# A change to a kernel

A Trainium2 kernel in Tile. Each change is traced through the code before it is run; then its result is given, and at the end why.

## The inputs

From the reference program:

~~~python
D_MODEL = 1024
BATCH = 1
SEQ = 128
DEPTH = 2
DEC_BATCH = 1
DEC_SEQ = 1024
PAST_LEN = 256
GRID_W = 64
N_EVEN = (DEPTH + 1) // 2
N_ODD = DEPTH // 2
HALF = D_MODEL // 2
S5_P = 16
S5_G = HALF // S5_P
S5_N = 64
S5_DT_MIN = 0.001
S5_DT_MAX = 0.1
DA_DK = 64
DA_DV = 2 * DA_DK
DA_HEADS = HALF // DA_DV
ROPE_THETA = 10000.0
ROPE_F = DA_DK // 4
Q_BLOCK = 128
SC_WIDTH = 3
LRU_WIDTH = HALF
LRU_BLOCKS = 8
LRU_BS = LRU_WIDTH // LRU_BLOCKS
LRU_CONV = 4
LRU_C = 8.0
D_FF = 2816
FFN_CONV = 3
AB_IN = 4 * HALF
CD_IN = 3 * HALF + 2 * LRU_WIDTH
EPS = 1e-6
kernel_name = "hybrid_s5_diffattn_shortconv_rglru_dit_step"
~~~

The reference program's inputs, by name, type and shape:

~~~text
x_prompt: float32 [1, 128, 1024]
x_sample: float32 [1, 1024, 1024]
cache_attn_k: float32 [1, 1, 256, 4, 2, 64]
cache_attn_v: float32 [1, 1, 256, 4, 128]
state_s5: float32 [1, 1, 2, 2, 32, 64]
state_rglru: float32 [1, 1, 2, 512]
c: float32 [1, 1024]
c_ctx: float32 [1024]
w_mod: float32 [2, 1024, 6144]
b_mod: float32 [2, 6144]
norm_g: float32 [2, 4, 1024]
w_in_ab: float32 [1, 1024, 2048]
w_out_ab: float32 [1, 1024, 1024]
s5_lam_re: float32 [1, 2, 32, 64]
s5_lam_im: float32 [1, 2, 32, 64]
s5_log_dt: float32 [1, 2, 32]
s5_b: float32 [1, 2, 2, 32, 64, 16]
s5_c: float32 [1, 2, 2, 32, 16, 64]
s5_d: float32 [1, 512]
s5_w_glu: float32 [1, 512, 512]
s5_b_glu: float32 [1, 512]
da_lam: float32 [1, 4, 64]
da_g: float32 [1, 128]
w_in_cd: float32 [1, 1024, 2560]
w_out_cd: float32 [1, 1024, 1024]
sc_conv_w: float32 [1, 3, 512]
lru_conv_w: float32 [1, 4, 512]
lru_conv_b: float32 [1, 512]
lru_w_a: float32 [1, 2, 8, 64, 64]
lru_b_a: float32 [1, 2, 512]
lru_w_x: float32 [1, 2, 8, 64, 64]
lru_b_x: float32 [1, 2, 512]
lru_lam: float32 [1, 2, 512]
ffn_w_up: float32 [2, 1024, 5632]
ffn_conv_w: float32 [2, 3, 5632]
ffn_conv_b: float32 [2, 5632]
ffn_w_down: float32 [2, 2816, 1024]
~~~

## The kernel

This version passes the check below. Parts that the changes do not touch are left out, as marked.

~~~python
import itertools
import math
from contextlib import ExitStack
import numpy as np
import concourse.bass as bass
import concourse.tile as tile
from concourse import mybir
F32 = mybir.dt.float32
F32R = mybir.dt.float32r
AF = mybir.ActivationFunctionType
OP = mybir.AluOpType
AX = mybir.AxisListType
PSUM = bass.MemoryType.PSUM
DRAM = bass.MemoryType.DRAM
T = 1152
# ... lines 16 to 44 left out
class K:
# ... lines 46 to 54 left out
    def nm(self, s="t"):
        self._n += 1
        return f"{s}_{self._n}"
# ... lines 58 to 61 left out
    def const(self, shape, name, dt=F32):
        return self.cst.tile(list(shape), dt, name=name)
# ... lines 64 to 66 left out
    def mm3(self, ps, xs, ys, first=True, last=True):
# ... lines 68 to 83 left out
    def split_w(self, src, shape, eng=None):
        raw = self.wr.tile(shape, F32, tag="wr", name=self.nm("wr"))
        i = self.nc.sync.dma_start(raw, src)
        if self.lastw is not None:
            self.behind(i, self.lastw)
            self.lastw = None
        self.wdma.append(i)
        return self.split(raw, shape, eng)
    def wcol(self, w, c0):
        return self.split_w(w[:, c0:c0 + 128].rearrange("(k p) c -> p k c", p=128), [128, 8, 128])
    def setup(self):
        nc, a = self.nc, self.a
        self.misc = self.const([128, 290], "misc")
        nc.sync.dma_start(self.misc, a["c_misc"])
        self.id = self.misc[:, 0:128]
        self.eye16 = self.misc[0:16, 128:144]
        self.sgn = self.misc[:, 144:145]
        self.rmask = self.misc[:, 146:290]
        self.mhalf = self.const([128, 1], "mhalf")
        nc.vector.memset(self.mhalf, -0.5)
        self.ones = self.const([128, 1], "ones")
        nc.vector.memset(self.ones, 1.0)
        self.epsc = self.const([128, 1], "epsc")
        nc.vector.memset(self.epsc, EPS)
        self.sel = []
        for v in range(2):
            s = self.const([128, 128], f"sel{v}", F32R)
            nc.vector.memset(f(s), 0.0)
            nc.vector.memset(f(s[:, v:v + 1]), 1.0)
            self.sel.append(s)
    def rstd(self, ss, n, name="rs"):
        nc = self.nc
        p, m = ss.shape
        v = self.sm([128, m], name + "v")
        nc.gpsimd.tensor_scalar(v[:p], ss, 1.0 / n, EPS, op0=OP.mult, op1=OP.add)
        r = self.sm([128, m], name)
        mh = self.mhalf[:p] if m == 1 else self.mhalf[:p].to_broadcast([p, m])
        nc.gpsimd.tensor_tensor(r[:p], v[:p], mh, op=OP.pow)
        return r[:p]
    def silu_cols(self, psp, tmp):
        nc, a = self.nc, self.a
        raw = tmp.tile([16, 128], F32, name="craw")
        nc.sync.dma_start(raw[0:8], a["c"].rearrange("o (k p) -> (o k) p", p=128))
        nc.sync.dma_start(raw[8:16], a["c_ctx"].rearrange("(k p) -> k p", p=128))
        act = tmp.tile([16, 128], F32, name="cact")
        nc.scalar.activation(act, raw, AF.Silu)
        ps = psp.tile([128, 16], F32, tag="pt", name="silps")
        nc.tensor.transpose(ps, act, self.id[0:16, 0:16])
        self.sil = self.const([128, 16], "sil")
        nc.vector.tensor_copy(self.sil, ps)
    GROW = {1: 0, 2: 1, 4: 2, 5: 3}
    def finish_row(self, ps, l, j, h0, w, rowp, tag):
        nc, a = self.nc, self.a
        bufs = {"bufs": 2} if tag == "V" else {}
        bm = rowp.tile([2, w], F32, tag=tag, name=self.nm("bm"), **bufs)
        nc.scalar.dma_start(bm, a["b_mod"][l:l + 1, j * D + h0:j * D + h0 + w].to_broadcast([2, w]))
        r = bm
        nc.vector.tensor_tensor(r, ps, bm, op=OP.add)
        if j in self.GROW:
            g = self.GROW[j]
            gm = rowp.tile([2, w], F32, tag=tag, name=self.nm("gm"), **bufs)
            nc.scalar.dma_start(gm, a["norm_g"][l, g:g + 1, h0:h0 + w].to_broadcast([2, w]))
            add = 1.0 if j in (1, 4) else 0.0
            nc.vector.scalar_tensor_tensor(r, r, add, gm, op0=OP.add, op1=OP.mult)
        nc.scalar.dma_start(self.rows(l, j)[:, h0:h0 + w], r)
    def rows(self, l, j):
        return self.scratch(f"rows{l}{j}", [2, D])
    def mod_pe(self, l, js, psp, rowp, tag):
        nc, a = self.nc, self.a
        for j in js:
            for h in range(2):
                ps = psp.tile([2, 512], F32, tag="ps", name=self.nm("mps"))
                for q in range(4):
                    wt = self.wr.tile([128, 2, 512], F32, tag="wr", name=self.nm("wm"))
                    nc.sync.dma_start(wt, a["w_mod"][l, q * 256:(q + 1) * 256, j * D + h * 512:j * D + h * 512 + 512]
                                      .rearrange("(k p) c -> p k c", p=128))
                    for i in range(2):
                        k = q * 2 + i
                        nc.tensor.matmul(ps, self.sil[:, k:16:8], wt[:, i], start=k == 0, stop=k == 7)
                    if q == 3:
                        self.finish_row(ps, l, j, h * 512, 512, rowp, tag)
                    yield
    def mod_cols(self, l, js, pool, ptag, psp, tag, bufs):
        nc = self.nc
        out = []
        for j in js:
            r = pool.tile([16, 128], F32, tag=ptag, name=self.nm("mcr"))
            nc.scalar.dma_start(r, self.rows(l, j).rearrange("v (k p) -> (v k) p", p=128))
            ps = psp.tile([128, 16], F32, tag=tag, bufs=bufs, name=self.nm("mcp"))
            nc.tensor.transpose(ps, r, self.id[0:16, 0:16])
            c = self.const([128, 2, 8], f"mc{l}{j}")
            nc.vector.tensor_copy(c.rearrange("p v k -> p (v k)"), ps)
            out.append(c)
        return out
    def mod_dve(self, l, j, h0, w, pool, psp, pstag, rowp, tag):
        nc, a = self.nc, self.a
        acc = [pool.tile([128, w], F32, tag="macc", bufs=2, name=self.nm("macc")) for _ in range(2)]
        for k in range(8):
            wt = pool.tile([128, w], F32, tag="mw", bufs=3, name=self.nm("mw"))
            nc.sync.dma_start(wt, a["w_mod"][l, k * 128:(k + 1) * 128, j * D + h0:j * D + h0 + w])
            for v in range(2):
                s = self.sil[:, v * 8 + k:v * 8 + k + 1]
                if k == 0:
                    nc.vector.tensor_scalar(acc[v], wt, s, None, op0=OP.mult)
                else:
                    nc.vector.scalar_tensor_tensor(acc[v], wt, s, acc[v], op0=OP.mult, op1=OP.add)
        ps = psp.tile([128, w], F32, tag=pstag, name=self.nm("mps"))
        for v in range(2):
            hi = pool.tile([128, w], F32R, tag="mw", bufs=3, name=self.nm("mhi"))
            nc.scalar.activation(hi, acc[v], AF.Copy)
            lo = pool.tile([128, w], F32R, tag="mw", bufs=3, name=self.nm("mlo"))
            nc.vector.tensor_tensor(lo, acc[v], f(hi), op=OP.subtract)
            nc.tensor.matmul(ps, self.sel[v], hi, start=v == 0, stop=False)
            nc.tensor.matmul(ps, self.sel[v], lo, start=False, stop=v == 1)
        self.finish_row(ps[0:2], l, j, h0, w, rowp, tag)
    def table(self, pool, tag, l, j, v, c0=0, w=D):
        nc = self.nc
        t = pool.tile([128, w], F32, tag=tag, name=self.nm(f"tab{l}{j}{v}_"))
        nc.scalar.dma_start(t, self.rows(l, j)[v:v + 1, c0:c0 + w].to_broadcast([128, w]))
        return t
    def sumsq(self, y, junk, n=""):
        nc = self.nc
        w = D // len(y)
        ss = self.sm([128, len(y)], "ss" + n)
        for i, p in enumerate(y):
            nc.scalar.activation(junk[:, i * w:i * w + w], p, AF.Square, accum_out=ss[:, i:i + 1])
# ... lines 210 to 214 left out
    def post(self, x, y, tmp, ga):
        nc = self.nc
        w = D // len(y)
        rs = self.rstd(self.sumsq(y, tmp if self.junk is None else self.junk), D)
# ... lines 219 to 222 left out
    def pre(self, t, x, tmp, cols, hh, hl):
        nc = self.nc
        sc, sh = (c[:, int(t == 8)] for c in cols)
# ... lines 226 to 228 left out
        for q in range(2):
            ps = self.pt.tile([128, 4, 128], F32, tag="pt", name=self.nm("tps"))
            h = self.cv.tile([128, 4, 128], F32, tag="cv", name=self.nm("h"))
            for i in range(4):
                b = q * 4 + i
                nc.tensor.transpose(ps[:, i], tmp[:, b * 128:(b + 1) * 128], self.id)
            for i in range(4):
                b = q * 4 + i
                nc.scalar.activation(h[:, i], ps[:, i], AF.Identity, scale=sc[:, b:b + 1], bias=sh[:, b:b + 1])
            hv = hh[:, q * 4:q * 4 + 4, ts]
            nc.vector.tensor_copy(hv, h)
            nc.gpsimd.tensor_tensor(hl[:, q * 4:q * 4 + 4, ts], h, f(hv), op=OP.subtract)
    def xsrc(self, t):
        return self.a["x_sample"][0, t * 128:(t + 1) * 128, :] if t < 8 else self.a["x_prompt"][0]
    def proj(self, W, hh, hl, psp, tag, ch, use):
        wh, wl = W
        for i0, i1 in ch:
            ps = psp.tile([128, 512], F32, tag=tag, name=self.nm("pps"))
            o = ps[:, :i1 - i0]
            self.mm3(o, [(wh[:, k, :], wl[:, k, :]) for k in range(8)],
                     [(hh[:, k, i0:i1], hl[:, k, i0:i1]) for k in range(8)])
            use(o, i0, i1)
    def tp(self, shape):
        n = int(np.prod(shape[1:]))
        if self.tpt is None or self.tpo + n > self.STn:
            self.tpt = self.ST.tile([128, self.STn], F32, tag=self.STt, name=self.nm("tp"))
# ... lines 255 to 260 left out
    def tt(self, a, b, op, out=None, eng=None):
        if out is None:
# ... lines 263 to 267 left out
    def add(self, a, b, out=None):
# ... lines 269 to 271 left out
    def ts(self, a, s0, s1=None, op0=OP.mult, op1=OP.add, out=None):
        if out is None:
            out = self.tp(a.shape)
        if s1 is None:
# ... lines 276 to 316 left out
    def s5_params(self, psp):
        nc, a = self.nc, self.a
        C = lambda shape, name: self.s5c.tile(list(shape), F32, name=name)
        def cols(dst, src, rows=32):
            ps = psp.tile([128, rows], F32, tag="p5", bufs=2, name=self.nm("cps"))
            nc.tensor.transpose(ps, src, self.id[:rows, :rows])
# ... lines 323 to 332 left out
        cols(lr, rl)
        cols(li, ri)
        cols(ld, rdb)
# ... lines 336 to 351 left out
        sh = self.tp([128, 32])
        nc.scalar.activation(sh, ang, AF.Sin, scale=0.5)
        cm = self.ts(self.mul(sh, sh), -2.0)
# ... lines 355 to 379 left out
        for _ in range(3):
            r, i = (self.tp([128, 32]) for _ in range(2))
# ... lines 382 to 403 left out
        self.h0 = C([128, 2, 32], "h0")
        for x in range(2):
# ... lines 406 to 408 left out
            cols(self.h0[:, x], st)
        er, ei = self.Lr[:, 0], self.Li[:, 0]
        for m in range(1, 7):
            r, i = (self.tp([128, 32]) for _ in range(2))
# ... lines 413 to 416 left out
        nc.vector.tensor_copy(self.ini, self.h0)
        t0, t1, t2, t3 = (self.tp([128, 32]) for _ in range(4))
        for t, p, q in ((t0, er, 0), (t1, ei, 1), (t2, er, 1), (t3, ei, 0)):
            nc.vector.tensor_tensor(t[lo], p[lo], self.h0[lo, q], op=OP.mult)
# ... lines 421 to 426 left out
        ps = psp.tile([16, 32], F32, tag="p5", bufs=2, name="dps")
        nc.tensor.transpose(ps, dr, self.id[:32, :32])
        nc.vector.tensor_copy(self.Dc, ps)
        self.fs = C([128, 2, 32], "fs")
    def s5_prep(self, b, psp):
# ... lines 432 to 438 left out
        E = [L([128, G_, 144], "E") for _ in range(2)]
        G.memset(E[0][:, :, 0:1], 1.0)
        G.memset(E[1][:, :, 0:1], 0.0)
        for m in range(7):
# ... lines 443 to 445 left out
            e0, e1 = E[0][:, :, 0:n], E[1][:, :, 0:n]
            for o, x0, x1, op in ((0, lr, li, OP.subtract), (1, li, lr, OP.add)):
                t0, t1 = Q("et", [128, G_, n]), Q("et", [128, G_, n])
                G.tensor_tensor(t0, e0, x0, op=OP.mult)
                G.tensor_tensor(t1, e1, x1, op=OP.mult)
# ... lines 451 to 453 left out
        if b % 2 == 0:
# ... lines 455 to 463 left out
            for x in range(2):
                nc.tensor.transpose(cps[:, x], craw[:, x].rearrange("q d n -> q (d n)"), self.id)
# ... lines 466 to 485 left out
        kp = [psp.tile([16, 4, 128], F32, tag="p5", bufs=2, name=self.nm("kps")) for _ in range(2)]
# ... lines 487 to 508 left out
        for r, x1, op in ((0, 1, OP.subtract), (1, 0, OP.add)):
# ... lines 510 to 514 left out
            for g in range(4):
                nc.tensor.transpose(ps[:, g], ba[:, g].rearrange("q i p -> q (i p)"), self.id)
            nc.scalar.activation(W[:, :, r], ps, AF.Copy)
        return ca, M, W, E
    def s5_main(self, b, tabs, psp):
# ... lines 520 to 524 left out
        S = lambda shape, n: self.ST.tile(list(shape), F32, tag="S", name=self.nm(n))
# ... lines 526 to 528 left out
        R = S([128, G_, 144], "R")
        for g in range(G_):
            nc.scalar.activation(R[:, g], self.rmask, AF.Copy, scale=self.rho[:, g0 + g:g0 + g + 1])
        x = [S([128, G_, 144], "x") for _ in range(4)]
        for q0, q1 in ((0, 2), (2, 4)):
            n = q1 - q0
            zp = [psp.tile([128, 2, 144], F32, tag="z", bufs=3, name=self.nm("zps")) for _ in range(2)]
# ... lines 536 to 547 left out
        for r, xi in ((1, x[2]), (0, x[0])):
            V.tensor_tensor(xi[up, :, 0], xi[up, :, 0], self.rin[up, r, g0:g0 + G_], op=OP.add)
            V.tensor_tensor(xi[lo, :, 127], xi[lo, :, 127], self.rin[lo, r, g0:g0 + G_], op=OP.add)
            X = S([128, 578], "X")
# ... lines 552 to 564 left out
        for e0, e1, op in ((E[0], E[1], OP.subtract), (E[1], E[0], OP.add)):
            y0, y1 = (S([128, G_, 144], "s") for _ in range(2))
            G.tensor_tensor(y1, v1, e1, op=OP.mult)
            V.tensor_tensor(y0, v0, e0, op=OP.mult)
# ... lines 569 to 584 left out
    def s5_final(self, psp):
        nc = self.nc
        V = nc.vector
        fin = self.ST.tile([128, 2, 32], F32, tag="S", name="fin")
        t = self.ST.tile([128, 4, 32], F32, tag="S", name="fint4")
# ... lines 590 to 595 left out
        ps = psp.tile([64, 128], F32, tag="p5", bufs=2, name="finps")
        nc.tensor.transpose(ps, fin.rearrange("q x g -> q (x g)"), self.id)
        ft = self.ST.tile([64, 128], F32, tag="S", name="fint")
# ... lines 599 to 602 left out
    def glu(self, gp, pin):
# ... lines 604 to 617 left out
        def split(i):
            if i < 16:
                h, l = G[i] = tile("g", NG, F32R), tile("g", NG, F32R)
                pin(nc.scalar.activation(v(h), Y[i], AF.Copy))
                pin((nc.vector if i >= NG // 2 else nc.gpsimd).tensor_tensor(v(l), Y[i], f(v(h)), op=OP.subtract))
# ... lines 623 to 627 left out
        def weight(i, eng):
            hi, lo = (x[:, i // 4 * 256:i // 4 * 256 + 256] for x in W[i % 4])
            pin(nc.scalar.activation(hi, raws[i], AF.Copy))
            pin(eng.tensor_tensor(lo, raws[i], f(hi), op=OP.subtract))
            raw(i + NS)
        raws, W = [], []
        for i in range(4):
            W.append([gp.tile([128, 512], F32R, tag="w", bufs=8, name=self.nm("gw")) for _ in "hl"])
        for i in range(NS):
            raw(i)
        for i in range(NY):
            load(i)
        bg = self.const([128, 4], "bglu")
        nc.sync.dma_start(bg, a["s5_b_glu"][0].rearrange("(m p) -> p m", p=128))
        yield
        for i in range(4):
            weight(i, nc.gpsimd)
            yield
        for i in range(NG // 2):
            split(i)
            yield
        for i in range(4, 8):
            weight(i, nc.vector if i > 4 else nc.gpsimd)
            if i != 5:
                yield
        psp = self.psG
        self.sigs = []
        for q in range(4):
            for m in range(4):
                ps = psp.tile([128, 288], F32, tag="z", name=self.nm("gps"))
                ms = slice(m * 128, m * 128 + 128)
                n = 0
                for k in range(4):
                    (wh, wl), (yh, yl) = W[k], G[q * 4 + k]
                    for x, y in ((wh, yh), (wh, yl), (wl, yh)):
                        pin(nc.tensor.matmul(ps, x[:, ms], y, start=n == 0, stop=n == 11))
                        n += 1
                if m == 3:
                    for i in (5, 6, 7):
                        split(q * 4 + i)
                sg = tile("s", NS)
                self.sigs.append(pin(nc.scalar.activation(sg, ps, AF.Sigmoid, bias=bg[:, m:m + 1])))
                pin(nc.vector.tensor_tensor(v(sg), Y[q * 4 + m], v(sg), op=OP.mult))
                load(q * 4 + m + NY)
                nc.sync.dma_start(y0[m][:, q * 288:q * 288 + 288], sg)
                if m == 0 and q:
                    split(q * 4 + 4)
                yield
    def norm0(self, hh, hl, xt, psp):
        nc = self.nc
        for t in range(NT):
            x = self.xr.tile([128, D], F32, tag="x", name=self.nm("x"))
            nc.scalar.dma_start(x, self.xsrc(t))
            j = self.xr.tile([128, D], F32, tag="j", bufs=1, name=self.nm("xj"))
            ss = self.sm([128, 1], "ss")
            nc.scalar.activation(j, x, AF.Square, accum_out=ss)
            rs = self.rstd(ss, D)
            nc.vector.tensor_scalar(x, x, rs, None, op0=OP.mult)
            for q in range(2):
                ps = psp.tile([128, 4, 128], F32, tag="z", bufs=3, name=self.nm("tps"))
                for i in range(4):
                    b = q * 4 + i
                    nc.tensor.transpose(ps[:, i, :], x[:, b * 128:(b + 1) * 128], self.id)
                nc.scalar.activation(xt[:, q * 4:q * 4 + 4, t * 128:(t + 1) * 128], ps, AF.Copy)
        sc, sh = self.mod_cols(0, (1, 0), self.ST, "S", psp, "z", 3)
        for i0, i1 in CH:
            for k in range(8):
                for v, s, e in ((0, i0, min(i1, TS)), (1, max(i0, TS), i1)):
                    if s < e:
                        nc.scalar.activation(xt[:, k, s:e], xt[:, k, s:e], AF.Identity, scale=sc[:, v, k:k + 1], bias=sh[:, v, k:k + 1])
                nc.vector.tensor_copy(hh[:, k, i0:i1], xt[:, k, i0:i1])
                (nc.gpsimd if k % 3 == 2 else nc.vector).tensor_tensor(
                    hl[:, k, i0:i1], xt[:, k, i0:i1], f(hh[:, k, i0:i1]), op=OP.subtract)
    def phase_a(self):
        nc, a = self.nc, self.a
        with ExitStack() as ctx:
            P = lambda name, bufs, **kw: ctx.enter_context(self.P(name, bufs, **kw))
            self.small = P("smalla", 4)
            big = P("biga", 2)
            self.wr = P("wr", 4)
            self.w = P("w", 2)
            self.whi = P("whi", 2)
            self.s5c = P("s5c", 1)
            psp = P("psa", 3, space=PSUM)
            hh = big.tile([128, 8, T], F32R, tag="big", name="hh")
            hl = big.tile([128, 8, T], F32R, tag="big", name="hl")
            with ExitStack() as tctx:
                PT = lambda name, bufs, **kw: tctx.enter_context(self.P(name, bufs, **kw))
                xt = PT("xT", 1).tile([128, 8, T], F32, name="xT")
                self.xr = PT("xr", 4)
                self.ST, self.STt, self.STn = PT("tpp", 10), "S", 576
                self.tpt = None
                for _ in self.mod_pe(0, (1, 0), psp, self.ST, "S"):
                    pass
                self.norm0(hh, hl, xt, psp)
                self.lam(psp)
                self.s5_params(psp)
            self.QT = P("QT", 3)
            QT = self.QT
            w = a["w_in_ab"][0]
            def block(b):
                us = self.scratch(f"us{b}", [128, 8, 144])
                uj = QT.tile([128, 8, 144], F32, tag="Q", name=self.nm("uj"))
                W = self.wcol(w, b * 128)
                def use(ps, i0, i1):
                    nc.scalar.activation(uj[:, :, i0 // 8:i1 // 8], ps.rearrange("p (c j) -> p j c", j=8), AF.Copy)
                self.proj(W, hh, hl, psp, "ps", CH, use)
                nc.sync.dma_start(us, uj)
                u = QT.tile([128, 8, 144], F32, tag="U", bufs=2, name=self.nm("u"))
                for j in range(8):
                    nc.sync.dma_start(u[j * 16:j * 16 + 16], us[:, j].rearrange("(g p) c -> p g c", p=16))
                self.U[b] = u
            self.U = {}
            with ExitStack() as tctx:
                PT = lambda name, bufs, **kw: tctx.enter_context(self.P(name, bufs, **kw))
                self.SL = PT("SL", 6)
                self.SP = PT("SP", 1)
                self.ST = PT("ST", 5)
                self.SC = PT("SC", 1)
                block(0)
                block(1)
                tabs = {0: self.s5_prep(0, psp)}
                for b in range(8):
                    if b < 7:
                        tabs[b + 1] = self.s5_prep(b + 1, psp)
                    with self.tc.high_priority(offset=160):
                        self.s5_main(b, tabs.pop(b), psp)
                    if b in (0, 2):
                        block(b // 2 + 2)
                self.s5_final(psp)
            self.qkv_v(hh, hl, psp)
            self.ctx_kv(psp)
            self.qkv_qk(hh, hl, psp, self.mod_pe(0, (2, 4, 3), psp, QT, "V"))
    KS = TS + 256 + 128
    def put_k(self, h, xs, src, k0, k1):
        d = self.scratch(f"kh{h}", [2, 2, 2, 64, self.KS])
        for m in range(2):
            for i, x in enumerate(xs):
                self.nc.sync.dma_start(d[m, x, :, :, k0:k1].rearrange("r p k -> p r k"),
                                       src[m * 64:m * 64 + 64, i, None, :].to_broadcast([64, 2, k1 - k0]))
    def ctx_kv(self, psp):
        nc, a = self.nc, self.a
        QT = self.QT
        vh = self.scratch("vh", [2, self.KS, 512])
        ck = QT.tile([128, 2, 512], F32, tag="Q", name="ck")
        nc.sync.dma_start(ck, a["cache_attn_k"][0, 0].rearrange("(b t) h m d -> t b (h m d)", t=128))
        for h in range(4):
            ps = psp.tile([128, 2, 128], F32, tag="ps", name=self.nm("ckps"))
            for b in range(2):
                nc.tensor.transpose(ps[:, b], ck[:, b, h * 128:h * 128 + 128], self.id)
            o = QT.tile([128, 2, 256], F32, tag="V", bufs=2, name=self.nm("cko"))
            pv = ps.rearrange("p b t -> p (b t)")
            nc.scalar.activation(o[:, 0].bitcast(F32R), pv, AF.Copy)
            nc.vector.tensor_tensor(o[:, 1], pv, o[:, 0], op=OP.subtract)
            self.put_k(h, (0, 1), o, 0, 256)
        cv = QT.tile([128, 2, 512], F32, tag="Q", name="cv")
        nc.sync.dma_start(cv, a["cache_attn_v"][0, 0].rearrange("(b t) h e -> t b (h e)", t=128))
        ch = QT.tile([128, 2, 512], F32, tag="Q", name="cvh")
        nc.scalar.activation(ch.bitcast(F32R), cv, AF.Copy)
        nc.vector.tensor_tensor(cv, cv, ch, op=OP.subtract)
        for x, y in ((0, ch), (1, cv)):
            nc.sync.dma_start(vh[x, 0:256].rearrange("(b t) e -> t b e", t=128), y)
    def qkv_v(self, hh, hl, psp):
        nc, a = self.nc, self.a
        QT = self.QT
        w = a["w_in_ab"][0]
        vh = self.scratch("vh", [2, self.KS, 512])
        for q in range(2):
            c0 = 1536 + q * 256
            cs = slice(q * 256, q * 256 + 256)
            W = [self.split_w(w[k * 512:(k + 1) * 512, c0:c0 + 256].rearrange("(k p) c -> p k c", p=128), [128, 4, 256])
                 for k in range(2)]
            for t in range(NT):
                ps = psp.tile([128, 512], F32, tag="ps", name=self.nm("vps"))
                ts = slice(t * 128, t * 128 + 128)
                self.mm3(ps[:, :256], [(hh[:, k, ts], hl[:, k, ts]) for k in range(8)],
# ... lines 804 to 813 left out
    def qkv_qk(self, hh, hl, psp, fill):
# ... lines 815 to 821 left out
        for h in range(4):
            for nme, off in (("k", 1024), ("q", 512)):
                W = self.wcol(w, off + h * 128)
                for _ in range(3):
                    next(fill)
# ... lines 827 to 829 left out
                self.proj(W, hh, hl, psp, "ps", CH, use)
                if nme == "k":
                    tp = psp.tile([128, 128], F32, tag="ps", name=self.nm("nkps"))
                    nc.tensor.transpose(tp, r[:, TS:T], self.id)
# ... lines 834 to 849 left out
        assert next(fill, 0) == 0
    def lam(self, psp):
# ... lines 852 to 860 left out
        self.nlam = self.const([128, 1], "nlam")
# ... lines 862 to 864 left out
        self.dag = self.const([128, 1], "dag")
        nc.scalar.dma_start(self.dag, a["da_g"][0].rearrange("(p o) -> p o", o=1))
        nc.vector.tensor_scalar(self.dag, self.dag, 1.0 - self.lam_init, None, op0=OP.mult)
    def attn(self):
# ... lines 869 to 871 left out
        with ExitStack() as ctx:
# ... lines 873 to 879 left out
            hctx = [ctx.enter_context(ExitStack()) for _ in range(3)]
# ... lines 881 to 887 left out
            def prep(h, part):
# ... lines 889 to 899 left out
                pin(nc.gpsimd.dma_start(o, i))
                heads[h, part] = x
            last = {}
            def pin(i):
                p = last.get(i.ins.engine)
                if p is not None:
                    self.behind(i, p)
                last[i.ins.engine] = i
                return i
            class Unit:
                pass
            units = []
            for h in range(4):
                for i in range(8):
                    units.append((h, i * 128, 0, 1280, i // 2, i % 2))
                units.append((h, TS, 1280, 128, 4, 0))
            heads, us = {}, []
            for t in units:
                u = Unit()
                u.h, u.q0, u.k0, u.n, u.c, u.i = t
                u.A, u.e, u.su, u.nb, u.tp, u.wf = {}, {}, {}, {}, {}, {}
                us.append(u)
            s0 = [self.sm([128, NT], "s0") for _ in range(4)]
            o2, done, todo = {}, [], []
            groups = lambda u: range(0, u.n // 128, 4)
            def S(u, m):
                A = u.A[m] = psA.tile([128, 1536], F32, tag="A", name=self.nm("sA"))
                for c in range(0, u.n, 512):
                    w = min(512, u.n - c)
                    for j in range(2):
                        pin(nc.tensor.matmul(A[:, c:c + w], heads[u.h, 2][:, m, u.q0:u.q0 + 128], heads[u.h, m][:, j, u.k0 + c:u.k0 + c + w],
                                             start=j == 0, stop=j == 1))
            def M(u, m):
                u.nb[m] = self.sm([128, 1], "nb")
                pin(nc.vector.tensor_reduce(u.nb[m], u.A[m][:, :u.n], axis=AX.X, op=OP.min))
            def E(u, m):
                u.e[m] = ep.tile([128, 1280], F32, tag=f"e{m}", name=self.nm("e"))
                u.su[m] = s0[u.h][:, u.q0 // 128:u.q0 // 128 + 1] if m == 0 else self.sm([128, 1], "su")
                pin(nc.scalar.activation(u.e[m][:, :u.n], u.A[m][:, :u.n], AF.Exp, bias=u.nb[m], scale=-1.0, accum_out=u.su[m]))
            def C(u, i):
                if i == 0:
                    u.ra = self.sm([128, 1], "ra")
                    pin(nc.vector.reciprocal(u.ra, u.su[1]))
                elif i == 1:
                    pin(nc.vector.scalar_tensor_tensor(u.ra, u.ra, u.su[0], self.nlam, op0=OP.mult, op1=OP.mult))
                else:
                    e0, e1 = u.e[0][:, :u.n], u.e[1][:, :u.n]
                    pin(nc.vector.scalar_tensor_tensor(e0, e1, u.ra, e0, op0=OP.mult, op1=OP.add))
            def T_(u, b):
                if b == 0:
                    u.w = us[us.index(u) - 1].w if u.i else [wt.tile([128, 10, 256], F32R, tag=f"w{x}", name=self.nm("w" + x)) for x in "hl"]
                if b not in groups(u):
                    return
                k = min(4, u.n // 128 - b)
                u.tp[b] = psT.tile([128, 4, 128], F32, tag="tp", name=self.nm("wtp"))
                for j in range(k):
                    pin(nc.tensor.transpose(u.tp[b][:, j], u.e[0][:, (b + j) * 128:(b + j + 1) * 128], self.id))
            def W_(u, b):
                if b in groups(u):
                    k = min(4, u.n // 128 - b)
                    u.wf[b] = osb.tile([128, 4, 128], F32, tag="wf", bufs=5, name=self.nm("wf"))
                    pin(nc.scalar.activation(u.wf[b][:, :k], u.tp[b][:, :k], AF.Copy))
            def H(u, b, act):
                if b in groups(u):
                    k = min(4, u.n // 128 - b)
                    vh, vl = (x[:, b:b + k, u.i * 128:u.i * 128 + 128] for x in u.w)
                    if act:
                        pin(nc.scalar.activation(vh, u.wf[b][:, :k], AF.Copy))
                    else:
                        pin(nc.vector.tensor_copy(vh, u.wf[b][:, :k]))
                    late = u in us[-2:]
                    pin((nc.vector if late else nc.gpsimd).tensor_tensor(vl, u.wf[b][:, :k], f(vh), op=OP.subtract))
            def sums(u, sp):
                for j, b in enumerate(u.qb):
                    pin(nc.tensor.matmul(sp[:, j:j + 1], o2[u.h][:, b * 128:b * 128 + 128], self.ones, start=True, stop=True))
            def mean(u, sp):
                e = s0[u.h][:, u.qb[0]:u.qb[-1] + 1]
                pin(nc.vector.scalar_tensor_tensor(e, e, EPS, e, op0=OP.mult, op1=OP.mult))
                pin(nc.vector.scalar_tensor_tensor(e, sp[:, :len(u.qb)], 1.0 / 128, e, op0=OP.mult, op1=OP.add))
            def root(h, b0, b1):
                r = s0[h][:, b0:b1]
                pin(nc.gpsimd.tensor_tensor(r, r, self.mhalf.to_broadcast([128, b1 - b0]), op=OP.pow))
            def rows(h, pt):
                rt = osb.tile([NT, 128], F32, tag="rt", bufs=1, name=self.nm("rt"))
                pin(nc.scalar.activation(rt, pt, AF.Copy))
                nc.sync.dma_start(self.scratch("rs", [4, NT, 128])[h], rt)
            def V(u):
                kbs, vb = (1, 10) if u.c == 4 else (10, 0)
                p = [u] if u.c == 4 else [us[us.index(u) - 1], u]
                u.qb = [x.q0 // 128 for x in p]
                w = len(p) * 128
                op = psO.tile([128, 512], F32, tag="o", name=self.nm("ops"))
# ... lines 992 to 996 left out
                if u.c == 3 and u.h:
                    pin(nc.tensor.transpose(pt, s0[u.h - 1], self.id))
                n = 0
                for b in range(kbs):
                    for x, y in ((0, 0), (0, 1), (1, 0)):
                        pin(nc.tensor.matmul(op[:, :w], heads[u.h, 3][:, x, vb + b], u.w[y][:, b, :w], start=n == 0, stop=n == 3 * kbs - 1))
# ... lines 1003 to 1007 left out
                pin(nc.scalar.activation(of[:, :ws], op[:, :ws], AF.Copy))
                if u.c == 3 and u.h:
                    rows(u.h - 1, pt)
                nc.sync.dma_start(self.scratch("y0", [8, 128, T])[4 + u.h][:, c0:c0 + w], of[:, :w])
                if u.h not in o2:
                    o2[u.h] = osb.tile([128, T], F32, tag="o2", name=self.nm("o2"))
                pin(nc.gpsimd.tensor_tensor(o2[u.h][:, c0:c0 + w], of[:, :w], of[:, :w], op=OP.mult))
                if pu:
                    todo.append((pu, of[:, w:w + 2]))
            def later():
                for u, sp in todo:
                    mean(u, sp)
                    if u.c == 4:
                        root(u.h, 0, NT)
                todo.clear()
            def last_rows():
                later()
                root(3, 0, 6)
                g(2)
                op = psO.tile([128, 512], F32, tag="o", name=self.nm("ops"))
                for u in done[-2:]:
                    sums(u, op[:, u.qb[0]:])
                for u in done[-2:]:
                    mean(u, op[:, u.qb[0]:])
                root(3, 6, 9)
                g(2)
                pin(nc.tensor.transpose(op[:NT, 384:512], s0[3], self.id))
                rows(3, op[:NT, 384:512])
            def fill(n):
                while n and vs:
                    if next(vs[0], 1):
                        vs.pop(0)
                        continue
                    n -= 1
            vs = []
            at = lambda j: us[j] if 0 <= j < len(us) else None
            do = lambda fn, j, *x: fn(us[j], *x) if 0 <= j < len(us) else None
            N = len(us)
            for j in range(4):
                prep(0, j)
            S(us[0], 0)
            M(us[0], 0)
            E(us[0], 0)
            S(us[0], 1)
            S(us[1], 0)
            for k in range(N + 3):
                do(M, k, 1)
                do(M, k + 1, 0)
                do(E, k, 1)
                do(S, k + 1, 1)
                if us[k + 1:] and us[k + 1].h == 2 and us[k + 1].c == 4:
                    hctx[1].close()
                    self.rsb = self.late.enter_context(self.P("rsb", 1, side="right"))
                    self.mctx = self.late.enter_context(ExitStack())
                    glu = self.glu(self.mctx.enter_context(self.P("gp", 1, side="right")), pin)
                    next(glu)
                if k == N - 1:
                    hctx[2].close()
                    hctx[0].close()
                    wo = self.mctx.enter_context(self.P("wo", 7, side="right"))
                    raws = self.out_raw(a["w_out_ab"][0], (4, 5, 6, 7, 0, 1, 2, 3), [(wo, "wo", D)])
                    raws = itertools.chain([next(raws) for _ in range(7)], raws)
                    g = lambda n=1: [next(glu, None) for _ in range(n)]
                    self.psG = self.mctx.enter_context(self.P("psG", 4, space=PSUM, side="right"))
                do(W_, k - 1, 0)
                do(T_, k - 1, 4)
                do(C, k, 0)
                do(H, k - 2, 8, False)
                do(C, k, 1)
                do(H, k - 2, 0, False)
                do(C, k, 2)
                later()
                do(E, k + 1, 0)
                do(S, k + 2, 0)
                do(W_, k - 1, 4)
                do(T_, k - 1, 8)
                fill(5)
                do(H, k - 2, 4, True)
                do(W_, k - 1, 8)
                if N - 10 <= k <= N:
                    next(glu)
                if k == N - 6:
                    next(glu)
                do(T_, k, 0)
                if k >= N:
                    fill(99)
                    g(2 if k == N else 1)
                fill(10)
                u = at(k - 2)
                if u and (u.i or u.c == 4):
                    vs.append(V(u))
                u = at(k)
                if u and u.h < 3 and u.c in (1, 2):
                    prep(u.h + 1, u.c * 2 - 2 + u.i)
            fill(999)
            last_rows()
            return glu, raws
    def rows_cols(self, srcs, psp, tag, out):
        nc = self.nc
        done = 0
        rows = []
        for s, n in srcs:
            rows += [(s, i) for i in range(n)]
        for b in range(0, len(rows), 128):
            m = min(128, len(rows) - b)
            r = self.mid.tile([128, 128], F32, tag="mid", name=self.nm("rows"))
            i = 0
            while i < m:
                s, k = rows[b + i]
                n = 1
                while i + n < m and rows[b + i + n][0] is s:
                    n += 1
                nc.scalar.dma_start(r[i:i + n], s[k * 128:(k + n) * 128].rearrange("(r p) -> r p", p=128))
                i += n
            ps = psp.tile([128, 512], F32, tag=tag, name=self.nm("rcps"))
            nc.tensor.transpose(ps[:, :m], r[:m], self.id[:m, :m])
            nc.vector.tensor_copy(out[:, b:b + m], ps[:, :m])
    def out_raw(self, w_out, ks, places, prev=None):
        for n, k in enumerate(ks):
            p, t, w = places[n % len(places)]
            raw = [p.tile([128, w], F32, tag=t, name=self.nm("wo")) for _ in range(D // w)]
            for i, r in enumerate(raw):
                self.lastw = self.nc.sync.dma_start(r, w_out[k * 128:(k + 1) * 128, i * w:i * w + w])
                if prev is not None:
                    self.behind(self.lastw, prev)
            yield k, raw, w
    def out_split(self, raws, W, sigs=None):
        nc = self.nc
        C = self.C1.tile([128, 8, D], F32R, tag="C1", name=self.nm("Wo"))
        for n, (k, raw, w) in enumerate(raws):
            if k < 4:
                hi, lo = (p.tile([128, D], F32R, tag=t, name=self.nm("wo")) for p, t in ((self.whi, "whi"), (self.w, "w")))
            else:
# ... lines 1141 to 1149 left out
    def mixer_out(self, l, W, xin, xout, hh, hl, keep={}):
        nc = self.nc
        ga = [self.table(self.C2, "C2", l, 2, 0), self.table(self.whi, "whi", l, 2, 1)]
        cols = self.mod_cols(l, (4, 3), self.nrm, "n", self.pt, "pt", 2)
        ysc = self.scratch(f"y{l}", [8, 128, T])
        for t in range(NT):
# ... lines 1156 to 1174 left out
            ps = [self.ps.tile([128, 512], F32, tag="ps", name=self.nm("ops")) for _ in range(2)]
# ... lines 1176 to 1184 left out
            self.pre(t, x, tmp, cols, hh, hl)
    def mod_piece(self, l, j, h0, w=256):
        self.mod_dve(l, j, h0, w, self.mp, self.pt, "pt", self.rp, "r")
    def ffn(self, l, hh, hl, acc, back):
# ... lines 1189 to 1192 left out
        for fb in range(NFB):
# ... lines 1194 to 1196 left out
            for c, (i0, i1, o0, o1) in enumerate(CHF):
                no = o1 - o0
                g = []
                for s in range(2):
# ... lines 1201 to 1223 left out
                    self.proj(W[s], hh, hl, self.ps, "ps", ((i0, i1),), use)
# ... lines 1225 to 1240 left out
    def down(self, grp, acc, w_down):
        nc = self.nc
        W = [self.split_w(w_down[fb * 128:(fb + 1) * 128, :], [128, D], nc.gpsimd) for _, _, fb in grp]
        for t in range(NT):
            ts = slice(t * 128, t * 128 + 128)
            for h in range(2):
                ps = self.pd.tile([128, 512], F32, tag="pd", name=self.nm("dps"))
                sl = slice(h * 512, h * 512 + 512)
                self.mm3(ps, [(mh[:, ts], ml[:, ts]) for mh, ml, _ in grp], [(wh[:, sl], wl[:, sl]) for wh, wl in W])
# ... lines 1250 to 1253 left out
    def ffn_end(self, acc, xin, ga, out=None, xout=None, cols=None, hh=None, hl=None):
        nc = self.nc
        for t in range(NT):
# ... lines 1257 to 1267 left out
            if out is None:
                self.pre(t, y, x, cols, hh, hl)
# ... lines 1270 to 1285 left out
    def mixer1(self, hh, hl):
        nc, a = self.nc, self.a
        V, A = nc.vector, nc.scalar
# ... lines 1289 to 1291 left out
        col = lambda i: cc[:, i:i + 1]
# ... lines 1293 to 1302 left out
        def P(c0, use):
            self.proj(self.wcol(w, c0), hh, hl, self.ps, "ps", CH, use)
        def conv_branch(j):
# ... lines 1306 to 1309 left out
            A.activation(y, x, AF.Copy, scale=col(24 + 4 + j))
            tap(y, x, col(24 + j), -1)
            tap(y, x, col(24 + 8 + j), 1)
            P(512 + j * 128, lambda ps, i0, i1: V.tensor_tensor(y[:, i0:i1], y[:, i0:i1], ps, op=OP.mult))
            emit(j, y)
        def lru_branch(j):
# ... lines 1316 to 1320 left out
            A.activation(xc, x, AF.Identity, scale=col(36 + 8 + j), bias=col(52 + j))
            for i, d in ((0, -2), (1, -1), (3, 1)):
                tap(xc, x, col(36 + 4 * i + j), d)
# ... lines 1324 to 1327 left out
            for d in range(2):
                r, i_, t_, m_ = tm[0], tm[1], tm[2], tm[3]
                for src, dst, bc in ((0, r, 8), (1, i_, 16)):
                    for i0, i1 in CH:
                        ps = self.pd.tile([128, 512], F32, tag="pd", name=self.nm("gps"))
                        self.mm3(ps[:, :i1 - i0], [(Wg[0][:, d * 2 + src], Wg[1][:, d * 2 + src])], [(xh[:, i0:i1], xl[:, i0:i1])])
                        A.activation(dst[:, i0:i1], ps[:, :i1 - i0], AF.Sigmoid, bias=col(bc + d * 4 + j))
# ... lines 1335 to 1342 left out
                h0 = self.h1c[:, d * 4 + j:d * 4 + j + 1]
                c0 = 0 if d == 0 else TS - 1
                c1 = TS if d == 0 else T - 1
                V.scalar_tensor_tensor(i_[:, c0:c0 + 1], r[:, c0:c0 + 1], h0, i_[:, c0:c0 + 1], op0=OP.mult, op1=OP.add)
# ... lines 1347 to 1364 left out
        ps = self.pt.tile([128, 512], F32, tag="pt", name="lfps")
        nc.tensor.transpose(ps[0:8, 0:128], self.lfin, self.id)
# ... lines 1367 to 1370 left out
    def lru_consts(self):
        nc, a = self.nc, self.a
        self.lruc = self.const([128, 64], "lruc")
# ... lines 1374 to 1379 left out
        self.hc, self.nc8 = self.const([128, 8], "hc"), self.const([128, 8], "nc8")
        self.ts(c8, 0.5, out=self.hc)
        self.ts(c8, -1.0, out=self.nc8)
        self.lfin = self.const([128, 8], "lfin")
# ... lines 1384 to 1392 left out
    def phase_c(self, late):
        nc, a = self.nc, self.a
        with ExitStack() as ctx:
# ... lines 1396 to 1403 left out
            for _ in self.out_split(raws, W, lambda n: self.sigs[n]):
                next(glu, None)
            for _ in glu:
# ... lines 1407 to 1413 left out
            self.ST, self.STt, self.STn = self.mid, "mid", T
            x1, x2, x3 = (self.scratch(n, [T, D]) for n in ("x1", "x2", "x3"))
            H = lambda: (self.A.tile([128, 8, T], F32R, tag="A", name=self.nm("hh")),
                         self.B.tile([128, 8, T], F32R, tag="B", name=self.nm("hl")))
# ... lines 1418 to 1421 left out
            self.cvc = [self.const([128, 176], f"cvc{l}") for l in range(2)]
# ... lines 1423 to 1426 left out
            hh, hl = H()
            self.mixer_out(0, W, self.xsrc, x1, hh, hl)
# ... lines 1429 to 1431 left out
            with self.P("mp", 1) as self.mp, self.P("rp", 2) as self.rp:
                self.ffn(0, hh, hl, acc, back)
# ... lines 1434 to 1436 left out
            hh, hl = H()
            ga = GA(0)
            cols = self.mod_cols(1, (1, 0), self.nrm, "n", self.pt, "pt", 2)
            self.ffn_end(acc, x1, ga, None, x2, cols, hh, hl)
            self.tpt = None
            self.lru_consts()
            keep = self.mixer1(hh, hl)
            hh, hl = H()
            for _ in self.out_split(self.out_raw(a["w_out_cd"][0], range(8), [(self.nrm, "n", D)] * 2 + [(self.cv, "cv", 512)] * 2 + [(self.C2, "C2", D), (self.wr, "wr", D)] + [(self.nrm, "n", D)] * 2, self.wdma[-3]), W):
                pass
            self.mixer_out(1, W, lambda t: x2[t * 128:t * 128 + 128], x3, hh, hl, keep)
            acc = ACC()
            self.ffn(1, hh, hl, acc, [])
# ... lines 1450 to 1476 left out
~~~

## The check

Each version is built for the chip and then run in the instruction-level simulator with its race detector on. The run must end, and the outputs must be finite and agree with the reference within bounds. A version can fail by a data race, a semaphore race, a deadlock, NaN or inf, wrong values, a read of memory that it has not written, or a refusal by the build. The simulator fills memory that was never written with NaN and refuses most reads of bytes that still belong to an earlier tile. Tile gives a tile its slot at its first write; tiles of one tag take their slots in the order in which the code first writes them, while other ready work may be reordered; a deadlock over slots is found when the kernel is built.

## Change 1, to the kernel above

~~~diff
--- before.py
+++ after.py
@@ -944,7 +944,10 @@
                     pin(nc.vector.scalar_tensor_tensor(u.ra, u.ra, u.su[0], self.nlam, op0=OP.mult, op1=OP.mult))
                 else:
                     e0, e1 = u.e[0][:, :u.n], u.e[1][:, :u.n]
-                    pin(nc.vector.scalar_tensor_tensor(e0, e1, u.ra, e0, op0=OP.mult, op1=OP.add))
+                    w = 1024 if u.n > 1024 and u in us[:26] else u.n
+                    pin(nc.vector.scalar_tensor_tensor(e0[:, :w], e1[:, :w], u.ra, e0[:, :w], op0=OP.mult, op1=OP.add))
+                    if w < u.n:
+                        pin(nc.gpsimd.scalar_tensor_tensor(e0[:, w:], e1[:, w:], u.ra, e0[:, w:], op0=OP.mult, op1=OP.add))
             def T_(u, b):
                 if b == 0:
                     u.w = us[us.index(u) - 1].w if u.i else [wt.tile([128, 10, 256], F32R, tag=f"w{x}", name=self.nm("w" + x)) for x in "hl"]
@@ -1054,6 +1057,7 @@
                 do(M, k, 1)
                 do(M, k + 1, 0)
                 do(E, k, 1)
+                do(H, k - 2, 0, False)
                 do(S, k + 1, 1)
                 if us[k + 1:] and us[k + 1].h == 2 and us[k + 1].c == 4:
                     hctx[1].close()
@@ -1074,25 +1078,24 @@
                 do(C, k, 0)
                 do(H, k - 2, 8, False)
                 do(C, k, 1)
-                do(H, k - 2, 0, False)
                 do(C, k, 2)
                 later()
+                do(W_, k - 1, 4)
                 do(E, k + 1, 0)
+                do(T_, k - 1, 8)
+                fill(10)
                 do(S, k + 2, 0)
-                do(W_, k - 1, 4)
-                do(T_, k - 1, 8)
                 fill(5)
-                do(H, k - 2, 4, True)
                 do(W_, k - 1, 8)
                 if N - 10 <= k <= N:
                     next(glu)
                 if k == N - 6:
                     next(glu)
                 do(T_, k, 0)
+                do(H, k - 2, 4, True)
                 if k >= N:
                     fill(99)
                     g(2 if k == N else 1)
-                fill(10)
                 u = at(k - 2)
                 if u and (u.i or u.c == 4):
                     vs.append(V(u))
~~~

### Trace

1. The diff, hunk by hunk.
- Hunk 1, `C(u, 2)`: the combine `e0 = e1*ra + e0` is split. VectorE takes columns `:w`. A new `nc.gpsimd.scalar_tensor_tensor` takes `w:`. It touches SBUF tags `e0`, `e1` and `u.ra`.
- Hunk 2: `H(k-2, 0)` moves up to just after `E(k, 1)`. It touches tags `wf`, `wh`, `wl`.
- Hunk 3: `W_(k-1, 4)` moves ahead of `E(k+1, 0)`. `T_(k-1, 8)` and `fill(10)` move ahead of `S(k+2, 0)`. `H(k-2, 4)` moves behind `T_(k, 0)`. It touches PSUM tags `tp`, `A`, `o`, SBUF `wf` (`bufs=5`), and the `pin` chains.

2. Ranges of the split. N = 36, nine units per head. Units with `u.n` = 1280 and index below 26 get w = 1024, so GpSimd covers 1024:1280. Unit 8 has n = 128, so w = 128 and no tail is issued. Unit 26 onward takes w = `u.n`. `E` writes `u.e[m][:, :u.n]`, so both pieces read written columns and together cover the old range.

3. Legality of the GpSimd instruction. `e0` and `e1` come from `ep.tile`, written as the exp output. `u.ra` comes from `self.sm`. The Trainium skill, "PSUM — Partial Sum Buffer", bars GpSimd from PSUM, and these operands are not from `psA`, `psT` or `psO`. All three start at partition 0 in fp32, and each partition reads its own row. Is `scalar_tensor_tensor` with a pointer scalar accepted on GpSimd? No printed line issues that form there, and the Trainium skill does not say. This stays open as a risk of refusal.

4. Ordering of the tail. `u.ra` is written by VectorE in `C(u, 1)` before `C(u, 2)` in code order. `T_(u, 8)` reads columns 1024:1280 one trip later. Both are tile dependencies, for which Tile generates the semaphores. Its GpSimd neighbours are the `vl` subtractions of `H(k-2, 8)` before and `H(k-2, 4)` after, all pinned in code order.

5. Does `H(k-2, 0)` read a written `wf`? Unit u has `T_(u, 0)` in trip u, then `W_(u, 0)`, `W_(u, 4)`, `W_(u, 8)` in trip u+1. All three `H` calls come in trip u+2. `u.w` is set in `T_(u, 0)`. At k = 0 and 1 `do` skips them, and at k = 2 unit 0's tiles exist.

6. Slots of `wf`, five. At the start of trip k three are live: (k-2; 0, 4, 8). `H(k-2, 0)` frees one, leaving 2. `W_(k-1, 0)` makes 3. `H(k-2, 8)` makes 2. `W_(k-1, 4)` makes 3. `W_(k-1, 8)` makes 4. `H(k-2, 4)` makes 3. The peak is 4 of 5, so each write finds a slot whose reader precedes it in code.

7. Slots of `tp`. The order is `W_(k-1,0)`, `T_(k-1,4)`, `W_(k-1,4)`, `T_(k-1,8)`, `W_(k-1,8)`, `T_(k,0)`. That alternation is unchanged, and every transpose follows the evacuation of the previous tile. For `e0`: `E(k+1, 0)` still precedes `T_(k-1, 8)`, the last reader of unit k-1, so three tiles are live as before. For `A`: `S(k+2, 0)` still follows `E(k+1, 0)`.

8. Does `V(u)` read `u.w` before it is complete? `vs.append(V(u))` for u = k-2 sits at the end of trip k, after the moved `H(k-2, 4)`. It is a generator, so it first runs in a `fill` of trip k+1 at the earliest. All three blocks of u and of its partner are written by then.

9. Pace of `V`. Each trip still offers 10 + 5 = 15 steps, in trips k+1 and k+2, and now finishes earlier. A full `V` has 10 × 3 = 30 matmuls. The yield lines (1003 to 1007) are left out.

10. Slots of `wh`/`wl`. A new pair is first written by `H(k-2, 0)` at the start of trip k. Take pair (0,1): `V` is appended at the end of trip 3 and runs in trips 4 and 5. Pair (2,3) is first written in trip 4, and pair (4,5) in trip 6. So for these pairs two generations overlap, as in the old order, where `H(k-2, 8)` was the first write and also preceded both fills of the trip. No `fill` lies between the old and new first-write positions. The number of `V` steps issued before each first write is therefore the same as in the old order, including around the single unit 8.

11. Pool closes. `hctx[1].close()` (k = 25) and the closes at k = 35 now follow `H(k-2, 0)`. That moves an access ahead of the close. The `fill` calls stay after it. In the tail, k ≥ 36 keeps `fill(99)`, `V(us[35])` is appended at k = 37, and it drains at k = 38 before `last_rows()`. `later()` still precedes all fills of a trip.

12. Weighing. Every moved read has its writer earlier in code, and slot demand stays within the counts traced. The riskiest moved access is `V` reading block 4:8 of `u.w`, closed by `do(H, k - 2, 4, True)` standing before `vs.append(V(u))`. The one open point is acceptance of the GpSimd `scalar_tensor_tensor`, and no printed line or stated rule refuses it. The forecast is a pass, with a build refusal as the main alternative.

Verdict before the run: it passes the check (chance of passing: 57 in 100).

### Result

The version was refused by the build.

~~~text
ValueError: I-4955: Engine Pool is invalid for TensorScalarPtr instruction. Must be DVE. A scalar_tensor_tensor runs only on the Vector engine (DVE), and the compiler refuses the program. Use nc.vector.scalar_tensor_tensor
  line 1460, in program: self.phase_c(self.attn())
  line 1081, in attn: do(C, k, 2)
  line 1047, in <lambda>: do = lambda fn, j, *x: fn(us[j], *x) if 0 <= j < len(us) else None
  line 950, in C: pin(nc.gpsimd.scalar_tensor_tensor(e0[:, w:], e1[:, w:], u.ra, e0[:, w:], op0=OP.mult, op1=OP.add))
~~~

## Trying a fix

Step 3 left this refusal open. The message rejects line 950, the tail of `C(u, 2)`: Pool cannot run `TensorScalarPtr`. The tail must stay on GpSimd in an accepted form; `root` prints one, `tensor_tensor` with a [128, 1] operand under `to_broadcast`. No other printed line repeats the slip.

~~~diff
--- before.py
+++ after.py
@@ -948,5 +948,6 @@
                     pin(nc.vector.scalar_tensor_tensor(e0[:, :w], e1[:, :w], u.ra, e0[:, :w], op0=OP.mult, op1=OP.add))
                     if w < u.n:
-                        pin(nc.gpsimd.scalar_tensor_tensor(e0[:, w:], e1[:, w:], u.ra, e0[:, w:], op0=OP.mult, op1=OP.add))
+                        pin(nc.gpsimd.tensor_tensor(e1[:, w:], e1[:, w:], u.ra.to_broadcast([128, u.n - w]), op=OP.mult))
+                        pin(nc.gpsimd.tensor_tensor(e0[:, w:], e0[:, w:], e1[:, w:], op=OP.add))
             def T_(u, b):
                 if b == 0:
~~~

Both new instructions are plain `tensor_tensor` forms on SBUF, as in `root`, so the refusal should go. The product overwrites columns 1024:1280 of `e1`, which no printed line reads after `C(u, 2)`. No tile is added. Each core stays on its own partitions. The remaining risk is a slot deadlock hidden by the early refusal, in the reordered `W_`, `T_`, `fill` and `H` calls, whose pools are partly left out. Chance of passing: 77 in 100.

The patched version passed the check.

The run confirms that the refusal is gone and that the reordered trip passes with the tail on GpSimd; it was not run on a chip, and no hunk was tested alone. The patch cures the fault and keeps the split. It gives up the single fused instruction and the tail values of `e1`, overwritten by the product. Another place to mend is the split itself: VectorE could combine all columns, giving up the GpSimd share.

## Why change 1 failed

The rule that decides the case is the build's own, stated in its message: a `scalar_tensor_tensor` is accepted only on the Vector engine. Memory space, shapes and ordering play no part; only the pairing of engine and instruction is wrong. Before the change, one VectorE instruction in `C` covered all of `:u.n`, so the combine met the rule.

On a chip. The build refuses this version, so no program exists and nothing reaches a chip.

The trace in hindsight. Step 3 reached the line, asked "Is `scalar_tensor_tensor` with a pointer scalar accepted on GpSimd?", and left it open. Step 12 then went wrong: "no printed line or stated rule refuses it" was taken as grounds for a pass. Acceptance was assumed from the absence of a known rule. The question was also too narrow: the message bars `scalar_tensor_tensor` itself on Pool, whatever its scalar.

The printed code pointed the other way. Every `scalar_tensor_tensor` in the printed lines of the passing kernel is issued on `nc.vector` or `V`, while GpSimd there computes only with `tensor_tensor`, `tensor_scalar` and `memset`. An untried pairing reached on trip 0 should have ranked above the closed ordering questions.

Step 4 has a false clause: `H(k-2, 4)` is not always the next GpSimd instruction after the tail, since `root` in `later()` and the `o2` product in `V`, run by `fill`, can come between; this played no part in the refusal. The counts of steps 2 and 6 hold. The patched version keeps the reordering that steps 5 to 11 traced, and its pass agrees with their outcome, though it does not test each step alone.

To carry over. When a change moves part of an instruction's work to another engine, check first that this engine has that instruction: `scalar_tensor_tensor` is Vector-only and the build refuses it on GpSimd. An engine and instruction pairing that appears nowhere in the passing kernel is an open risk, not grounds for a pass.
